# A change to a kernel

A Trainium2 kernel in raw Bass. Each change is traced through the code before it is run; then its result is given, and at the end why.

## The inputs

From the reference program:

~~~python
D_MODEL = 1024
BATCH = 1
SEQ = 256
DEPTH = 1
HEAD_DIM = 64
BRANCH_WIDTH = D_MODEL // 2
N_BRANCHES = 4
N_HEADS = BRANCH_WIDTH // HEAD_DIM
SSM_HEADS = N_HEADS
SSM_GROUPS = 2
SSM_STATE = 128
SSM_CONV = 4
SSM_CHUNK = 256
SSM_BC = SSM_GROUPS * SSM_STATE
SSM_CONV_DIM = BRANCH_WIDTH + 2 * SSM_BC
MOBA_BLOCK = 256
MOBA_TOPK = 3
MOBA_Q_CHUNK = 64
FOX_Q_BLOCK = 128
SWA_WINDOW = 128
SWA_KV_HEADS = 2
REL_BUCKETS = 32
REL_MAX_EXACT = REL_BUCKETS // 2
REL_MAX_DISTANCE = 1024
N_BIAS_HEADS = 2 * N_HEADS
D_FF = 256 * math.ceil(8 * D_MODEL / 3 / 256)
NORM_EPS = 1e-6
SPLIT_SIZES = (
    BRANCH_WIDTH,
    SSM_CONV_DIM,
    SSM_HEADS,
    3 * BRANCH_WIDTH,
    3 * BRANCH_WIDTH,
    N_HEADS,
    BRANCH_WIDTH,
    2 * SWA_KV_HEADS * HEAD_DIM,
    N_BRANCHES * D_MODEL,
)
D_IN_PROJ = sum(SPLIT_SIZES)
SPLIT_POINTS = [int(v) for v in np.cumsum(SPLIT_SIZES)[:-1]]
CHUNK = 64
Q_BLOCK = 128
N_MIX_HEADS = D_MODEL // HEAD_DIM
RWKV_DECAY_LORA = 64
def setup_inputs(seed=0):
    out = dict(first_inputs(seed))
    for name, value in second_inputs(seed + 1).items():
        if name != "x":
            out[name + "_2"] = value
    return out
def setup_inputs(seed=0):
    import zlib
    import numpy as np
    out = dict(_drawn_inputs(seed))
    spreads = {}
    factors = {'conv_b': 3.3,
     'sinks': 2.795,
     'rwkv_w2_2': 6.622,
     'rwkv_a0_2': 4.159,
     'rwkv_k_k_2': 118.866,
     'rwkv_k_a_2': 3.15,
     'rwkv_gn_g_2': 15.496,
     'rwkv_gn_b_2': 39.949,
     'mla_q_norm_g_2': 8.0,
     'mla_kv_norm_g_2': 8.0,
     'mla_q_qk_g_2': 8.0,
     'mla_k_qk_g_2': 8.0,
     'gdn_o_norm_g_2': 13.124,
     'ln_ffn_g_2': 3.564,
     'rwkv_r_k_2': 4.069}
    for name, (base, spread) in spreads.items():
        noise = np.random.default_rng([zlib.crc32(name.encode()), seed]).standard_normal(out[name].shape)
        drawn = base * np.exp(spread * noise) if base else spread * noise
        out[name] = jnp.asarray(drawn.astype(out[name].dtype))
    for name, factor in factors.items():
        out[name] = (out[name] * factor).astype(out[name].dtype)
    return out
~~~

## The kernel

This version passes the check below. Parts that the changes do not touch are left out, as marked.

~~~python
from contextlib import ExitStack
import concourse.bass as bass
from concourse import mybir
F32 = mybir.dt.float32
F32R = mybir.dt.float32r
I32 = mybir.dt.int32
ALU = mybir.AluOpType
ACT = mybir.ActivationFunctionType
AX_X = mybir.AxisListType.X
P = 128
S = 256
TT = S // P
D = 1024
KD = D // P
# ... lines 15 to 26 left out
LEVELS = 7
# ... lines 28 to 41 left out
JOBS = [("in1", i, j) for i in range(11) for j in range(2)]
JOBS += [("gate", i, j) for i in range(8) for j in range(2)]
# ... lines 44 to 50 stand in the diff
SPLIT_IN2 = 3
SPLIT = ("in1", "branch", "out1", "ffn1", "down1", "out2", "ffn2", "down2")
PIECE = 2048
PIECES = [(n, i, j) for n, i, w in CHUNKS if n in SPLIT or (n == "in2" and i < SPLIT_IN2)
# ... lines 55 to 57 left out
PIECE_AT = {p: k for k, p in enumerate(PIECES)}
GATE_PIECE = 2 * 512
GATE_PIECES = [(i, j) for i in range(8) for j in range(4)]
# ... lines 61 to 76 left out
P2COL, NP2 = columns(PARAMS2)
# ... lines 78 to 90 left out
    return sum(1 for p in PIECES[:PIECE_AT[kind, index, j] + 1] if p[0] in counted)
def norm_fills(n):
    return [(("norm", n, b), 4 + b) for b in range(4)]
def ring(names, banks, start=0):
    return [(name, banks[(start + k) % len(banks)]) for k, name in enumerate(names)]
HIGH = [4, 5, 6, 7]
ALL8 = [4, 5, 6, 7, 0, 1, 2, 3]
FILLS = norm_fills(0) + [(("table",), 4)]
# ... lines 99 to 106 left out
HALVES = [(0, 1), (2, 3), (4, 5)]
BY_B, BY_K = [[(kind, g) for both in HALVES for g in both] for kind in ("by_b", "by_k")]
# ... lines 109 to 112 left out
BETWEEN = {("rw", 1): [("av", 0), ("av", 1)], ("rw", 2): [("gq_r", 0), ("gq_r", 1)], ("rw", 3): [("gk_r", 0), ("gk_r", 1)],
           ("rw", 4): [("decay", g) for g in range(3)], ("rw", 5): [("beta", 0), ("beta", 1)],
           ("rw", 6): [("g_e",), ("g_k",)] + [("gkk", g) for both in HALVES for g in both],
           ("gd", 1): [("st",), ("gqk", 0), ("gqk", 1)], ("gd", 2): [("sa", 1), ("gqk", 2), ("gqk", 3)],
# ... lines 117 to 122 stand in the diff
        out += [(fam, "p", lv, g) for g in range(3)] + BETWEEN.get((fam, lv), [])
        out += [(fam, "t" if lv < LEVELS - 1 else "tt", lv, g) for g in range(3)] + AFTER.get((fam, lv), [])
# ... lines 125 to 134 stand in the diff
FILL_USES = []
_seen = [0] * 8
for _name, _b in FILLS:
    FILL_USES.append(_seen[_b])
    _seen[_b] += 1
def build(nc, x, weights, params, params2, consts, tables, rel_bias, norm_final, positions, table_dram, out):
    with ExitStack() as ctx:
        def sb(name, shape, dt=F32):
            return ctx.enter_context(nc.sbuf_tensor(name, shape, dt))
        sems = {}
        def sem(name):
            if name not in sems:
                sems[name] = ctx.enter_context(nc.semaphore(name))
            return sems[name]
        places = {}
        def placed(name, shape):
            places[name] = (nc.sbuf_base + 31) // 32 * 32
            return sb(name, shape)
        def over(name, place, at, shape):
            return nc.alloc_sbuf_tensor_at(name, [P] + shape, F32R, offset=places[place] + 4 * at)
        rings = [placed(f"weights{i}", [P, SLOT]) for i in range(NRING)]
        RING_LOW = [over(f"RING_LOW{i}", f"weights{i}", 0, [SLOT]) for i in range(NRING)]
        X = sb("X", [P, TT, D])
        HN = placed("HN", [P, TT, D])
# ... lines 159 to 165 stand in the diff
        STAT = sb("STAT", [P, 64])
        SM8 = placed("SM8", [P, 1792])
        DECAY_PARTS = over("DECAY_PARTS", "SM8", 1280, [512])
        PICK = [placed(f"PICK{i}", [P, NH]) for i in range(2)]
        PICK = [over(f"PICK_PARTS{i}", f"PICK{i}", 0, [NH]) for i in range(2)]
# ... lines 171 to 176 stand in the diff
        IN2_HIGH, IN2_LOW = over("IN2_HIGH", "ARENA", 11008, [KD, S]), over("IN2_LOW", "ARENA", 13056, [KD, S])
        W_HIGH = [[over(f"W_HIGH{b}{i}", "ARENA", at, [PIECE]) for i, at in enumerate(ats)]
# ... lines 179 to 202 left out
        P2 = BIAS[:, :, :].rearrange("p a b -> p (a b)")
# ... lines 204 to 206 left out
        def level_mask(lv, n=4):
# ... lines 208 to 242 left out
        A3, KK, GM, BON, GG, LW, G3, E3, T3 = [area(2816 + 768 * i, 3, S) for i in range(9)]
        GZ = area(9728, 12, S)
        GQ, GK, GV, GGT = [GZ[:, 3 * i:3 * i + 3, :] for i in range(4)]
        GKB = area(12800, 3, S)
        GKE, GQD, GKD = [area(13568 + 384 * i, 3, P) for i in range(3)]
        BTk, KTk, GKT = [HN[:, 0, 384 * i:384 * (i + 1)] if i < 2 else area(14720, 384) for i in range(3)]
        VT = HN[:, 1, 0:768].rearrange("p (c w) -> p c w", c=2)
        GVT = area(15104, 2, 384)
        GSQ = [GKB, area(13568, 3, S)]
        STRICT = {"rw": area(15872, NM, P), "gd": area(8192, NM, P)}
        CORNERS = area(15104, NM, HD)
        YE, YQ = area(15872, 3, S), area(16640, 3, S)
# ... lines 255 to 257 left out
        UM, VD = {"rw": UMR, "gd": UMG}, {"rw": VDR, "gd": VDG}
# ... lines 259 to 272 left out
        SQQ = area(19520, 8, QK)
# ... lines 274 to 280 stand in the diff
            return BK[FILLS[FILL_AT[name]][1]]
        def job_bank(job):
            return BK[JOB_AT[job] % 4]
        def fill_arrived(eng, name):
            eng.wait_ge(sem("fills_written"), FILL_AT[name] + 1)
            return bank_of(name)
        def fill_out(ins, name):
            ins.then_inc(sem(f"fill_out{FILLS[FILL_AT[name]][1]}"), 1)
        def wait_fill_out(eng, name):
            f = FILL_AT[name]
            eng.wait_ge(sem(f"fill_out{FILLS[f][1]}"), FILL_USES[f] + 1)
        def job_arrived(eng, job):
            eng.wait_ge(sem("jobs_written"), JOB_AT[job] + 1)
            return job_bank(job)
        def job_out(ins, job):
            ins.then_inc(sem(f"job_out{JOB_AT[job] % 4}"), 1)
        def wait_job_out(eng, job):
            j = JOB_AT[job]
            eng.wait_ge(sem(f"job_out{j % 4}"), j // 4 + 1)
        def piece_parts(k):
            kind, i, _ = PIECES[k]
# ... lines 302 to 325 left out
        def wait_piece_used(eng, k):
# ... lines 327 to 329 left out
            elif kind in ("ffn1", "ffn2", "in1", "in2"):
                eng.wait_ge(sem("jobs_written"), JOB_AT[kind, i, j] + 1)
            elif kind == "branch":
                eng.wait_ge(sem("jobs_written"), JOB_AT[kind, i, 2 * j + 1] + 1)
            elif kind in ("out1", "out2"):
                eng.wait_ge(sem("jobs_written"), JOB_AT[kind, i, 1] + 1)
            elif PIECES[k + 1:k + 2] and PIECES[k + 1][0] == kind:
                eng.wait_ge(sem(kind + "_pieces_read"), pieces_before(kind, i, j, (kind,)))
            else:
                eng.wait_ge(sem("fills_written"), FILL_AT[kind, 3] + 1)
# ... lines 340 to 345 left out
        def wait_gate_piece_used(eng, p):
            i, j = GATE_PIECES[p]
            if j == 3:
                eng.wait_ge(sem("jobs_written"), JOB_AT["gate", i, 1] + 1)
# ... lines 350 to 363 left out
        def _(sp):
# ... lines 365 to 371 stand in the diff
                if k == 0:
                    sp.wait_ge(sem("x0_in"), 16)
                if k == 1:
                    sp.wait_ge(sem("consts_in"), 16 * 3)
                src = weights[OFFSET[k]:OFFSET[k + 1]].rearrange("(p n) -> p n", p=P)
                if k == 0:
                    to, src = [a.rearrange("p (k n) -> p k n", k=KD) for a in (rings[0][:, 0:width], src)]
                    sp.dma_start(to[:, :, 0:256], src[:, :, 0:256]).then_inc(sem("first_weights_in"), 16)
                    sp.dma_start(to[:, :, 256:384], src[:, :, 256:384]).then_inc(sem("weights_in0"), 16)
                    continue
                if k == 2:
                    sp.dma_start(NF[:, :], norm_final).then_inc(sem("late_in"), 16)
                    sp.dma_start(POS[:, :], positions).then_inc(sem("late_in"), 16)
                sp.dma_start(rings[k % NRING][:, 0:width], src).then_inc(sem(f"weights_in{k % NRING}"), 16)
            for b in range(4):
                wait_fill_out(sp, ("down2", b))
# ... lines 388 to 390 left out
            sp.wait_ge(sem("out_stored"), 16 * 4)
# ... lines 392 to 411 left out
        def _(pe):
            state = {"fill": 0, "job": 0, "operand": None}
            def wait_operand(k):
                if state["operand"] is not None:
                    if k % 2 == 0:
                        wait_fill_out(pe, (*state["operand"], k // 2))
                    if k == KD - 1:
                        state["operand"] = None
            def open_fill(name):
                f = state["fill"]
                assert FILLS[f][0] == name, (FILLS[f], name)
                b = FILLS[f][1]
                if FILL_USES[f]:
                    pe.wait_ge(sem(f"fill_out{b}"), FILL_USES[f])
                return BK[b]
# ... lines 427 to 432 left out
            def close_fill(ins):
                state["fill"] += 1
                ins.then_inc(sem("fills_written"), 1)
            def open_job(job):
                j = state["job"]
                assert JOBS[j] == job, (JOBS[j], job)
                if j >= 4:
                    pe.wait_ge(sem(f"job_out{j % 4}"), j // 4)
                return BK[j % 4]
            def close_job(ins):
                state["job"] += 1
                ins.then_inc(sem("jobs_written"), 1)
            def chunk(kind, i, k, n):
# ... lines 446 to 453 stand in the diff
            def keep_running(n):
                j = state["job"]
                if j >= 4:
                    pe.wait_ge(sem(f"job_out{j % 4}"), j // 4)
                for _ in range(n):
                    pe.matmul(BK[j % 4][:, 0:P], ident, ident, start=True, stop=True)
            def norm_transposes(n, meanwhile):
# ... lines 461 to 464 left out
                for tt in range(TT):
                    keep_running(meanwhile[tt])
                    pe.wait_ge(sem(f"hn{tt}_ready"), n + 1)
                    for b in range(4):
# ... lines 469 to 474 left out
                        if tt == TT - 1:
                            ins.then_inc(sem("fills_written"), 1)
# ... lines 477 to 482 left out
            def product3(o, left, right, first=True, last=True, at=0):
                n = len(left[0])
                for k in range(n):
                    wait_operand(at + k)
                    for a, b in ((0, 0), (0, 1), (1, 0)):
                        ins = pe.matmul(o, left[a][k], right[b][k], start=(first and k == 0 and a + b == 0),
                                        stop=(last and k == n - 1 and a == 1))
                return ins
# ... lines 491 to 501 left out
            def f_job(kind, i, j):
                w = chunk(kind, i, KD, 4 * P)
                o = open_job((kind, i, j))
                for t in range(2):
                    ins = product_f(o[:, t * S:(t + 1) * S], w, (2 * j + t) * P)
                close_job(ins)
# ... lines 508 to 535 left out
            first = (FIRST_HIGH, FIRST_LOW)
# ... lines 537 to 539 left out
            for n, low in enumerate(("first_low_by_pool", "first_low_by_dve")):
                pe.wait_ge(sem(low), 1)
                ks = range(4 * n, 4 * n + 4)
# ... lines 543 to 742 left out
            def down(kind, high, low, nk, ready, fills):
# ... lines 744 to 747 left out
                def part(c, k, b):
                    t, (tt, dc) = 2 * c + k, divmod(b, 2)
                    w = split_piece(kind, c // 2, c % 2)
                    return product3(o[b][:, :], [[part[:, t, tt * P:(tt + 1) * P]] for part in (high, low)],
                                    [[part[:, k, dc * 512:(dc + 1) * 512]] for part in w],
                                    first=(t == 0), last=(t == nk - 1))
# ... lines 754 to 846 left out
            def row_sums(o, src):
                for c in range(2):
                    for t in range(3):
                        ins = pe.matmul(o[32 * c:32 * c + 32, :], HEADS[:, 32 * t:32 * t + 32], src[:, t, c * P:(c + 1) * P],
                                        start=(t == 0), stop=(t == 2))
                return ins
# ... lines 853 to 898 left out
            spread_rows([("kk_r", 0), ("kk_r", 1)], KROWS)
# ... lines 900 to 910 stand in the diff
                o = open_fill(name)
# ... lines 912 to 927 left out
            for spots in head_pairs("by_b"):
# ... lines 929 to 932 left out
                for q in range(2):
                    for o, n, m, c, h in spots:
                        pb, t = place(h)
                        a = c * P + q * HD
                        ins = pe.matmul(o[q * HD:(q + 1) * HD, n * S + P:(n + 1) * S], A3[pb:pb + HD, t, a:a + HD],
# ... lines 938 to 951 stand in the diff
                    pb, t = place(h)
# ... lines 953 to 957 left out
            def removed_values():
                for g in range(6):
                    wait_fill_out(pe, ("by_k", g))
                for c in range(2):
                    wait_fill_out(pe, ("v_T", c))
# ... lines 963 to 1077 left out
            def delta_after(lv):
# ... lines 1079 to 1081 left out
                elif lv == 2:
                    wait_fill_out(pe, ("sa", 1))
# ... lines 1084 to 1107 left out
            def inverse(fam, part, after=None):
                um, vd, turn = UM[fam], VD[fam], 0 if fam == "rw" else 1
                for lv in range(1, LEVELS - 1):
                    for g in range(3):
                        pe.wait_ge(sem("masked_by_pool"), 15 * turn + 3 * (lv - 1) + g + 1)
                        if lv == 1:
                            pe.wait_ge(sem("inverse_started"), 3 * turn + g + 1)
# ... lines 1115 to 1119 left out
                    for g in range(3):
                        wait_fill_out(pe, (fam, "p", lv, g))
                        if lv > 1:
                            pe.wait_ge(sem("turned_by_dve"), 15 * turn + 3 * (lv - 2) + g + 1)
# ... lines 1124 to 1129 stand in the diff
                    for n in range(4):
                        ins = pe.matmul(o[HD:P, n * HD:(n + 1) * HD], STRICT[fam][0:HD, 4 * g + n, HD:P], TMC[0:HD, 4 * g + n, :],
# ... lines 1132 to 1137 stand in the diff
                    o = open_fill((fam, "tt", LEVELS - 1, g))
                    for n in range(4):
# ... lines 1140 to 1150 stand in the diff
                wait_fill_out(pe, ("av", c))
            solve(("sa", 0), "rw", RR, 0)
            inverse("gd", delta_between, delta_after)
            wait_inverse("gd")
            for name in (("gv_T", 0), ("gv_T", 1), ("gk_T",)):
# ... lines 1156 to 1162 stand in the diff
                    if k == 0:
                        assert open_job(("out2", dc, tt)) is o
                        state["job"] += 1
# ... lines 1166 to 1172 stand in the diff
                elif k == 3 and tt == TT - 1:
                    ins.then_inc(sem("first_halves"), 1)
# ... lines 1175 to 1194 left out
            outputs([("o", 0), ("o", 1)], [(SA, GAT)], lambda t: GQD[:, t, :], ST)
# ... lines 1196 to 1201 stand in the diff
            for k in range(4, KD):
# ... lines 1203 to 1215 left out
            def hidden_tile(o, n, w, t, ks):
                return product3(o[:, n * S:(n + 1) * S], [[part[:, k, t * P:(t + 1) * P] for k in ks] for part in w],
                                [[part[:, k, :] for k in ks] for part in (OVER_HT, OVER_HN)],
                                first=(ks[0] == 0), last=(ks[-1] == KD - 1), at=ks[0])
# ... lines 1220 to 1254 left out
        def staged(job):
            if job == ("in2", 6, 0):
                return area(24320, 512)
            return (area(15872, 2, 512) if job[0:2] == ("in2", 4) else STG)[:, STAGED[job] % 2, :]
        @block.scalar
        def _(act):
# ... lines 1261 to 1300 left out
            def scale_second(m):
                act.wait_ge(sem("token_scales"), 2 * TOKEN_NORMS[m] + 2)
                src, scale = (HN, TWO_SCALES[:, 1, 1:2]) if m == 2 else (X, RSTD[:, 1:2])
                act.activation(HN[:, 1, 512:D], src[:, 1, 512:D], ACT.Copy, scale=scale).then_inc(sem("hn1_second"), 1)
            def split_high(k):
                if k >= len(PIECES):
                    return
                kind, i, _ = PIECES[k]
                slot, turn = weight_slots(kind, i)
                act.wait_ge(sem(f"weights_in{slot}"), 16 * turn)
# ... lines 1311 to 1316 left out
                elif PIECES[k] in FIRST_HIDDEN:
                    wait_piece_used(act, PIECE_AT["out2", 1, 0])
                elif PIECES[k] == ("ffn2", 1, 0):
                    act.wait_ge(sem("first_hidden_read"), 1)
                elif PIECES[k] == ("in1", 2, 0):
                    wait_piece_used(act, PIECE_AT["in1", 0, 0])
                elif k >= 2 and kind != "out2" and PIECES[k] != ("in1", 1, 0):
                    wait_piece_used(act, k - 2)
                act.activation(like_source(piece_parts(k)[0], k), piece_source(k), ACT.Copy).then_inc(sem("pieces_high"), 1)
# ... lines 1326 to 1334 left out
            def stage(job, reader):
                o = job_arrived(act, job)
                n = len(stage_readers)
# ... lines 1338 to 1344 stand in the diff
                if p >= len(GATE_PIECES):
                    return
                slot, turn = weight_slots("gate", GATE_PIECES[p][0])
                act.wait_ge(sem(f"weights_in{slot}"), 16 * turn)
                if p >= 2:
                    wait_gate_piece_used(act, p - 2)
                high, _, src = gate_parts(p)
                act.activation(high, src, ACT.Copy).then_inc(sem("gate_high"), 1)
            def conv_tap(n, release=True):
                job, half, _ = conv_tile(n)
# ... lines 1355 to 1362 left out
                    ins = act.activation(ACC[:, n % 2, :], src, ACT.Identity, bias=bias, scale=w[3])
# ... lines 1364 to 1370 stand in the diff
                act.wait_ge(sem("conv_sum"), n + 1)
                act.activation(TH[:, n % 2, :], ACC[:, n % 2, :], ACT.Tanh).then_inc(sem("conv_tanh"), 1)
# ... lines 1373 to 1381 left out
            def take_fill(name, dst, n, scale=1.0, rows=P):
                o = fill_arrived(act, name)
                fill_out(act.activation(dst, o[0:rows, 0:n], ACT.Copy, scale=scale), name)
            def flat(t):
                return t.rearrange("p a b -> p (a b)")
# ... lines 1387 to 1423 left out
            for tt in range(TT):
                o = job_arrived(act, ("in1", 10, tt))
                act.activation(SILZ[:, tt, :], o[:, :], ACT.Tanh, scale=0.5).then_inc(sem("z_tanh"), 1)
# ... lines 1427 to 1602 left out
            act.activation(LO[:, 1, :], LO[:, 1, :], ACT.Tanh, scale=0.5).then_inc(sem("lora_by_act"), 1)
# ... lines 1604 to 1623 left out
            act.activation(BETA, BETA, ACT.Tanh, scale=0.5).then_inc(sem("beta_tanh"), 1)
# ... lines 1625 to 1658 left out
            conv_tap(15)
# ... lines 1660 to 1686 stand in the diff
                    for g in range(3):
                        take_fill((fam, "p", lv, g), flat(PMC[:, 4 * g:4 * g + 4, :]), 256)
# ... lines 1689 to 1691 left out
                for g in range(3):
# ... lines 1693 to 1705 stand in the diff
                        take_fill(("av", c), RR[:, c, :], 384, -1.0)
                elif lv == 5:
# ... lines 1708 to 1712 left out
                    for q in range(2):
                        half = slice(q * HD, (q + 1) * HD)
# ... lines 1715 to 1721 left out
            def delta_between(lv):
# ... lines 1723 to 1729 stand in the diff
                    take_fill(("y", 1), YE[:, 2, :], S)
                elif lv == 3:
                    act.wait_ge(sem("decayed_by_pool"), 4)
                    for c in range(2):
                        take_fill(("gv_T", c), GVT[:, c, :], 384)
                    take_fill(("gk_T",), GKT, 384)
# ... lines 1736 to 1742 stand in the diff
            take_fill(("sa", 0), SA[:, 0, :], 384)
            inverse("gd", delta_between, delta_after)
# ... lines 1745 to 1750 left out
                act.activation(flat(GQ[:, a:b, :]), o[:, 0:(b - a) * S], ACT.Square).then_inc(sem("o_squares"), 1)
# ... lines 1752 to 1758 stand in the diff
            for tt in range(TT):
# ... lines 1760 to 1780 left out
        def _(dve):
# ... lines 1782 to 1788 left out
            def flat(t):
                return t.rearrange("p a b -> p (a b)")
# ... lines 1791 to 1850 left out
            def conv_taps(n):
                job, half, _ = conv_tile(n)
                w, _ = conv_weights(n)
# ... lines 1854 to 1865 left out
            def conv_out(n):
                dve.wait_ge(sem("conv_tanh"), n + 1)
                dve.scalar_tensor_tensor(out=conv_tile(n)[2], in0=TH[:, n % 2, :], scalar=1.0, in1=ACC[:, n % 2, :],
                                         op0=ALU.add, op1=ALU.mult).then_inc(sem("conv_done"), 1)
# ... lines 1870 to 2325 left out
            conv_taps(15)
# ... lines 2327 to 2337 stand in the diff
            dve.transpose(at[:, :, HD:P], at[:, :, 0:HD]).then_inc(sem("masks_turned"), 1)
            fill_arrived(dve, ("v_T", 1))
            for q in range(2):
                half = slice(q * HD, (q + 1) * HD)
# ... lines 2342 to 2346 left out
                link(dve.tensor_tensor(um, at, level_mask(0) if fam == "rw" else um, ALU.mult))
# ... lines 2348 to 2354 left out
            def turn(fam, lv, g):
# ... lines 2356 to 2362 left out
            def inverse(fam, part, after=None):
                for lv in range(1, LEVELS - 1):
# ... lines 2365 to 2367 left out
                    for g in range(3):
                        turn(fam, lv, g)
# ... lines 2370 to 2375 stand in the diff
                    dve.memset(UM[fam][HD:P, 4 * g:4 * g + 4, :], 0.0).then_inc(sem("halves_zeroed"), 1)
            def rwkv_between(lv):
# ... lines 2378 to 2410 left out
                elif lv == 6:
# ... lines 2412 to 2416 left out
                    dve.wait_ge(sem("first_masks_by_pool"), 2)
# ... lines 2418 to 2423 stand in the diff
                    r = rhs[:, 1, :].rearrange("p (t q w) -> p q t w", q=2, w=HD)[:, par]
                    src = o[:, 0:3 * HD].rearrange("p (t w) -> p t w", t=3)
                    fill_out(dve.tensor_tensor(r, r, src, ALU.subtract), (name, par))
            def inner_products(gs):
                dve.wait_ge(sem("decayed_by_pool"), 1)
                for g in gs:
                    m = GAT[:, 2 * g:2 * g + 2, :]
# ... lines 2431 to 2437 stand in the diff
                        ins = dve.tensor_scalar(ST[:, t, :], o[:, t * HD:(t + 1) * HD], GM[:, t, P - 1:P], EGC[:, t:t + 1],
# ... lines 2439 to 2452 left out
                elif lv == 4:
                    wait_fill_out(dve, ("gn_ss",))
                    dve.reciprocal(NROWS, NROWS).then_inc(sem("norm_rows"), 1)
                    for t in range(3):
# ... lines 2457 to 2463 stand in the diff
                    wait_fill_out(dve, ("av", 1))
                    subtract_state("r1", RR)
                elif lv == 4:
                    dve.wait_ge(sem("y2_split"), 1)
                    for name, a, b in ((("gn_r", 0), 0, 2), (("gn_r", 1), 2, 3)):
                        o = fill_arrived(dve, name)
# ... lines 2470 to 2489 stand in the diff
                    ins = dve.tensor_tensor(dst[:, 2 * g:2 * g + 2, :], o[:, :, q, :],
# ... lines 2491 to 2494 left out
            split_low(PIECE_AT["out2", 0, 0])
            o = fill_arrived(dve, ("gst",))
# ... lines 2497 to 2502 stand in the diff
                dve.wait_ge(sem("o_squares"), name[1] + 1)
                for n, t in enumerate(tiles):
                    ins = dve.scalar_tensor_tensor(out=GKB[:, t, :], in0=o[:, n * S:(n + 1) * S], scalar=prm2("o_norm"),
# ... lines 2506 to 2509 left out
            wait_fill_out(dve, ("o", 1))
# ... lines 2511 to 2522 stand in the diff
                dve.wait_ge(sem("y2_ready"), 2 + tiles[-1])
                dve.sem_inc(sem(f"fill_out{FILLS[FILL_AT[name]][1]}"), 1)
            last_low(2)
            wait_piece_used(dve, PIECE_AT["out2", 1, 0])
# ... lines 2527 to 2556 left out
        def _(pool):
# ... lines 2558 to 2657 left out
def kernel(**inputs):
# ... lines 2659 to 2676 left out
    r, k, v, zw_za, zg, lat, gd = np.split(w2, np.cumsum([384, 384, 384, 128, 128, 416]), axis=1)
    rw = np.concatenate([zw_za, zg, k, v, r], axis=1)
# ... lines 2679 to 2682 left out
        "gate": lambda i: k_tiles(splits["gate"][:, i * 512:(i + 1) * 512]),
# ... lines 2684 to 2709 left out
    for lv in range(LEVELS):
# ... lines 2711 to 2738 left out
    after = np.where(key >= t, 0.0, NEG)
# ... lines 2740 to 2759 left out
~~~

## The check

Each version is built for the chip and then run in the instruction-level simulator with its race detector on. The run must end, and the outputs must be finite and agree with the reference within bounds. A version can fail by a data race, a semaphore race, a deadlock, NaN or inf, wrong values, a read of memory that it has not written, or a refusal by the build. The simulator fills memory that was never written with NaN and refuses most reads of bytes that still belong to an earlier tile. The race detector takes semaphore waits and drains, with what follows from them, as order. Queue order serves between TensorE's matmuls and transposes, except in the row-tile case below; on another engine it does not order a compute instruction's write after an earlier compute instruction's read, whatever the distance. It also counts as data races, when nothing orders them, two engines on one PSUM bank and 32-partition quadrant, reads included; two matmuls from different row tiles of one tiling mode into one bank and quadrant; and two Pool instructions in which different Q7 cores both read or both write the same 16 partitions, the cores being counted from each operand's start partition. A wait on an engine's compute instruction covers its earlier compute instructions. Most reads of SBUF or PSUM bytes last written under another tensor's name are refused, padding included.

## Change 1, to the kernel above

~~~diff
--- before.py
+++ after.py
@@ -44,7 +44,7 @@
 JOBS += [("branch", i, j) for i in range(4) for j in range(4)]
 JOBS += [("out1", i, j) for i in range(2) for j in range(2)]
 JOBS += [("ffn1", i, j) for i in range(FF1_CHUNKS) for j in range(2)]
-JOBS += [("in2", i, j) for i in range(7) for j in range(3 if i == 3 else 2)]
+JOBS += [("in2", i, j) for i in range(7) for j in range({3: 3, 6: 1}.get(i, 2))]
 JOBS += [("out2", i, j) for i in range(2) for j in range(2)]
 JOBS += [("ffn2", i, j) for i in range(FF2_CHUNKS) for j in range(2)]
 JOB_AT = {j: k for k, j in enumerate(JOBS)}
@@ -117,6 +117,8 @@
            ("gd", 3): [("gn_mean", 0), ("gn_mean", 1), ("gqk", 4), ("gqk", 5)]}
 AFTER = {("gd", 1): [("r1", 0), ("r1", 1)], ("gd", 2): [("y", 0), ("y", 1)],
          ("gd", 3): [("gv_T", 0), ("gv_T", 1), ("gk_T",), ("gn_ss",)], ("gd", 4): [("gn_r", 0), ("gn_r", 1)]}
+GATE_FILL = {"rw": ("gate", 1), "gd": ("gate", 2)}
+GATE_BANK = JOB_AT["in2", 6, 0] % 4
 def inverse_fills(fam):
     out = []
     for lv in range(1, LEVELS):
@@ -125,10 +127,13 @@
     return out
 POST = [("du", 0), ("gst",), ("gr1", 0), ("gr1", 1), ("du", 1), ("o", 0), ("o", 1), ("o_ss",),
         ("o_r", 0), ("o_r", 1)]
-FILLS += [(("kk_r", 0), 5), (("kk_r", 1), 6), (("bonus", 0), 7), (("bonus", 1), 4), (("g_ss",), 5),
+FILLS += [(("kk_r", 0), 5), (("kk_r", 1), 6), (("bonus", 0), 7), (("bonus", 1), 4),
           (("b_T",), 6), (("k_T",), 7), (("v_T", 0), 4), (("v_T", 1), 6)]
-FILLS += list(zip(BY_B, (7, 4, 3, 0, 6, 7))) + [(("yM_T",), 4)]
-FILLS += ring(BY_K + inverse_fills("rw") + [("sa", 0)] + inverse_fills("gd"), [3, 0, 1, 5, 6, 7, 4, 2])
+FILLS += list(zip(BY_B, (7, 4, 3, 0, 6, 7))) + [(("g_ss",), 5), (("gate", 0), GATE_BANK), (("yM_T",), 4)]
+_lists = [BY_K + inverse_fills("rw"), [("sa", 0)] + inverse_fills("gd")]
+_banks = ring(_lists[0] + _lists[1], [3, 0, 5, 6, 7, 4, 2])
+FILLS += _banks[:len(_lists[0])] + [(GATE_FILL["rw"], GATE_BANK)]
+FILLS += _banks[len(_lists[0]):] + [(GATE_FILL["gd"], GATE_BANK)]
 FILLS += ring(POST, HIGH)
 FILLS += norm_fills(3) + [(("down2", b), 4 + b) for b in range(4)]
 FILL_AT = {name: k for k, (name, _) in enumerate(FILLS)}
@@ -159,7 +164,7 @@
         HT = placed("HT", [P, KD, S])
         PRM = sb("PRM", [P, NP1])
         CST = sb("CST", [P, NC])
-        NF = sb("NF", [P, D])
+        NF = placed("NF", [P, D])
         RELB = sb("RELB", [32, 2 * NH])
         POS = sb("POS", [P, TT], I32)
         BIAS = placed("BIAS", [P, 16, S])
@@ -171,6 +176,8 @@
         negident = sb("negident", [P, P])
         one_minus_mu = sb("one_minus_mu", [P, 11])
         ARENA = placed("ARENA", [P, 26112])
+        Y_RW_AT = (P2COL["uq"][0] + 7) // 8 * 8
+        Y_RW_LOW, Y_MLA_LOW = over("Y_RW_LOW", "BIAS", Y_RW_AT, [3, S]), over("Y_MLA_LOW", "NF", 0, [2, S])
         OVER_HT, OVER_HN = over("OVER_HT", "HT", 0, [KD, S]), over("OVER_HN", "HN", 0, [KD, S])
         MIX_LOW = over("MIX_LOW", "ARENA", 17408, [KD, S])
         FIRST_HIGH, FIRST_LOW = over("FIRST_HIGH", "BIAS", 0, [KD, S]), over("FIRST_LOW", "BIAS", KD * S, [KD, S])
@@ -274,7 +281,11 @@
         QTm, KTm = area(20288, MH, S), area(21312, MH, S)
         COS, SIN, ROT = area(22336, TT, 16), area(22368, TT, 16), area(19520, 4, 128)
         YM = NF[:, 0:512].rearrange("p (t w) -> p t w", t=TT)
-        YT2 = HT
+        Y_RW = P2[:, Y_RW_AT:Y_RW_AT + 3 * S].rearrange("p (t w) -> p t w", t=3)
+        Y_MLA = NF[:, 0:512].rearrange("p (t w) -> p t w", t=2)
+        Y_GD = HT[:, 5:8, :]
+        def y2_low(k):
+            return Y_RW_LOW[:, k, :] if k < 3 else Y_MLA_LOW[:, k - 3, :] if k < 5 else OVER_HT[:, k, :]
         HF2 = area(24576, 2, 512)
         BK = [ctx.enter_context(nc.psum_tensor(f"bank{i}", [P, 512], F32)) for i in range(8)]
         def bank_of(name):
@@ -365,7 +376,9 @@
             for k, (kind, i, width) in enumerate(CHUNKS):
                 if k >= NRING:
                     was, n = CHUNKS[k - NRING][0:2]
-                    if (was, n, 0) in PIECE_AT:
+                    if (was, n) == ("in2", 6):
+                        sp.wait_ge(sem("fills_written"), FILL_AT[GATE_FILL["gd"]] + 1)
+                    elif (was, n, 0) in PIECE_AT:
                         sp.wait_ge(sem("pieces_split"), max(PIECE_AT[p] for p in PIECES if p[:2] == (was, n)) + 1)
                     else:
                         sp.wait_ge(sem("jobs_written"), max(JOB_AT[j] for j in JOBS if j[:2] == (was, n)) + 1)
@@ -446,8 +459,8 @@
                 slot, turn = weight_slots(kind, i)
                 pe.wait_ge(sem(f"weights_in{slot}"), 16 * turn)
                 return rings[slot][:, 0:k * n].rearrange("p (k n) -> p k n", k=k)
-            def product_f(o, w, a, n=P):
-                for k in range(KD):
+            def product_f(o, w, a, n=P, ks=range(KD)):
+                for k in ks:
                     wait_operand(k)
                     ins = pe.matmul(o, w[:, k, a:a + n], HT[:, k, :], start=(k == 0), stop=(k == KD - 1))
                 return ins
@@ -900,11 +913,8 @@
             f_job("in2", 5, 1)
             pe.wait_ge(sem("heads_done"), NP + MH)
             head_sums([("bonus", 0), ("bonus", 1)], T3, "rw_squares", 2)
-            f_job("in2", 6, 0)
-            pe.wait_ge(sem("gdn_squares"), 2)
-            o = open_fill(("g_ss",))
-            row_sums(o[:, 0:P], GSQ[0])
-            close_fill(row_sums(o[:, P:2 * P], GSQ[1]))
+            last_chunk = chunk("in2", 6, KD, 512)
+            close_job(product_f(open_job(("in2", 6, 0))[:, 0:S], last_chunk, 0))
             pe.wait_ge(sem("rw_factors"), 1)
             pe.wait_ge(sem("factors_by_pool"), 1)
             for name, src in ((("b_T",), A3), (("k_T",), K3)):
@@ -938,14 +948,18 @@
                                         ARENA[pb:pb + HD, 3584 + t * S + a:3584 + t * S + a + P], start=True, stop=True)
                         if q == 1 and n == 1:
                             close_fill(ins)
-            f_job("in2", 6, 1)
+            pe.wait_ge(sem("gdn_squares"), 2)
+            o = open_fill(("g_ss",))
+            row_sums(o[:, 0:P], GSQ[0])
+            close_fill(row_sums(o[:, P:2 * P], GSQ[1]))
+            wait_job_out(pe, ("in2", 6, 0))
+            close_fill(product_f(open_fill(("gate", 0))[:, 0:S], last_chunk, P))
             o = open_fill(("yM_T",))
             for j in range(2):
                 for tt in range(TT):
                     ins = pe.transpose(o[:, j * S + tt * P:j * S + (tt + 1) * P],
                                        YM[:, tt, j * P:(j + 1) * P], ident)
             close_fill(ins)
-            wait_job_out(pe, ("in2", 6, 0))
             both = ARENA[:, 2048:2048 + 2 * 1536].rearrange("p (q w) -> p q w", q=2)
             for spots in head_pairs("by_k"):
                 for o, n, m, c, h in spots:
@@ -1124,6 +1138,10 @@
                         close_fill(block_products(open_fill((fam, "t", lv, g)), g, um, PMC))
                     if after:
                         after(lv)
+                gate = GATE_FILL[fam]
+                wait_fill_out(pe, ("gate", gate[1] - 1))
+                gate_out, first, second = bank_of(gate)[:, 0:S], 2, 2 if fam == "rw" else 5
+                product_f(gate_out, last_chunk, (gate[1] + 1) * P, ks=range(first))
                 for g in range(3):
                     wait_fill_out(pe, (fam, "t", LEVELS - 2, g))
                     o = open_fill((fam, "p", LEVELS - 1, g))
@@ -1132,6 +1150,8 @@
                                         start=True, stop=True)
                     close_fill(ins)
                 part(LEVELS - 1)
+                if fam == "gd":
+                    product_f(gate_out, last_chunk, (gate[1] + 1) * P, ks=range(first, second))
                 for g in range(3):
                     wait_fill_out(pe, (fam, "p", LEVELS - 1, g))
                     pe.wait_ge(sem("turned_by_dve"), 15 * turn + 12 + g + 1)
@@ -1140,11 +1160,12 @@
                         ins = pe.matmul(o[0:HD, n * HD:(n + 1) * HD], PMC[HD:P, 4 * g + n, :], um[HD:P, 4 * g + n, :],
                                         start=True, stop=True)
                     close_fill(ins)
+                assert FILLS[state["fill"]][0] == gate
+                close_fill(product_f(gate_out, last_chunk, (gate[1] + 1) * P, ks=range(second, KD)))
             def wait_inverse(fam):
                 for g in range(3):
                     wait_fill_out(pe, (fam, "tt", LEVELS - 1, g))
                 pe.wait_ge(sem("halves_zeroed"), 3 if fam == "rw" else 6)
-            wait_job_out(pe, ("in2", 6, 1))
             inverse("rw", rwkv_between)
             wait_inverse("rw")
             for c in range(2):
@@ -1156,7 +1177,8 @@
                 wait_fill_out(pe, name)
             solve(("du", 0), "gd", GVT, 0)
             for b in range(4):
-                pe.wait_ge(sem(f"fill_out{b}"), sum(bank == b for _, bank in FILLS))
+                if b != GATE_BANK:
+                    pe.wait_ge(sem(f"fill_out{b}"), sum(bank == b for _, bank in FILLS))
             def out2(dc, tt, ks):
                 o = job_bank(("out2", dc, tt))
                 for k in ks:
@@ -1166,7 +1188,7 @@
                     j, n = divmod(k, 4)
                     w = split_piece("out2", dc, j)
                     pe.wait_ge(sem("y2_split"), max(2, k - 2))
-                    ins = product3(o[:, :], [[part[:, k, tt * P:(tt + 1) * P]] for part in (OVER_HN, OVER_HT)],
+                    ins = product3(o[:, :], [[part[:, tt * P:(tt + 1) * P]] for part in (OVER_HN[:, k, :], y2_low(k))],
                                    [[part[:, n, :]] for part in w], first=(k == 0), last=(k == KD - 1), at=k)
                 if k == KD - 1:
                     ins.then_inc(sem("jobs_written"), 1)
@@ -1196,6 +1218,7 @@
             out2(1, 0, range(4))
             pe.wait_ge(sem("o_squares"), 2)
             close_fill(row_sums(open_fill(("o_ss",))[:, 0:P], GQ))
+            wait_fill_out(pe, GATE_FILL["gd"])
             out2(1, 1, range(4))
             pe.wait_ge(sem("norm_rows"), 4)
             spread_rows([("o_r", 0), ("o_r", 1)], KROWS)
@@ -1338,7 +1361,8 @@
                 if n >= 2:
                     act.wait_ge(sem(stage_readers[n - 2][0]), stage_readers[n - 2][1])
                 stage_readers.append(reader)
-                act.activation(staged(job), o[:, :], ACT.Copy)
+                n = S if job == ("in2", 6, 0) else 2 * S
+                act.activation(staged(job)[:, 0:n], o[:, 0:n], ACT.Copy)
                 return o
             stage_readers = []
             def gate_high(p):
@@ -1364,7 +1388,7 @@
                 else:
                     ins = act.activation(ACC[:, n % 2, :], src, ACT.Copy, scale=w[3])
                 ins.then_inc(sem("conv_tap"), 1)
-                if half and release:
+                if (half or job == ("in2", 6, 0)) and release:
                     act.wait_ge(sem("conv_tap"), n + 1)
                     act.sem_inc(sem(f"job_out{JOB_AT[job] % 4}"), 1)
             def conv_tanh(n):
@@ -1660,27 +1684,26 @@
             act.wait_ge(sem("conv_done"), 14)
             for src, dst in zip((GQ, GK), GSQ):
                 act.activation(dst[:, :, :], src[:, :, :], ACT.Square).then_inc(sem("gdn_squares"), 1)
+            take_fill(("b_T",), BTk, 384)
+            take_fill(("k_T",), KTk, 384)
             conv_tanh(14)
+            for c in range(2):
+                take_fill(("v_T", c), VT[:, c, :], 384)
             conv_tanh(15)
             conv_tap(16)
-            take_fill(("b_T",), BTk, 384)
-            take_fill(("k_T",), KTk, 384)
-            for c in range(2):
-                take_fill(("v_T", c), VT[:, c, :], 384)
+            def gate_tanh(n):
+                o = fill_arrived(act, ("gate", n))
+                act.activation(GGT[:, n, :], o[:, 0:S], ACT.Tanh, scale=0.5).then_inc(sem("gg_tanh"), 1)
             for g in range(6):
-                if g == 2:
-                    act.activation(GGT[:, 0, :], job_bank(("in2", 6, 0))[:, S:2 * S], ACT.Tanh, scale=0.5)\
-                        .then_inc(sem("gg_tanh"), 1)
-                elif g == 4:
+                if g == 4:
                     conv_tanh(16)
                 o = fill_arrived(act, ("by_b", g))[:, :].rearrange("p (n q w) -> p n q w", n=2, q=2)
                 act.activation(STRICT["rw"][:, 2 * g:2 * g + 2, :], o[:, :, 1, :], ACT.Copy).then_inc(sem("strict_by_act"), 1)
                 fill_out(act.activation(MB[:, 2 * g:2 * g + 2, :], o[:, :, 0, :], ACT.Copy), ("by_b", g))
             row_roots(("g_ss",), GROWS, 2 * P, 1.0, 0)
             act.activation(SPARE, SMALL[0], ACT.Tanh)
-            o = job_arrived(act, ("in2", 6, 1))
-            act.activation(flat(GGT[:, 1:3, :]), o[:, :], ACT.Tanh, scale=0.5).then_inc(sem("gg_tanh"), 1)
-            take_fill(("yM_T",), flat(YT2[:, 3:5, :]), 512)
+            gate_tanh(0)
+            take_fill(("yM_T",), flat(Y_MLA), 512)
             def inverse(fam, part, after=None):
                 turn = 0 if fam == "rw" else 1
                 for lv in range(1, LEVELS - 1):
@@ -1693,13 +1716,14 @@
                     o = fill_arrived(act, (fam, "p", LEVELS - 1, g))
                     fill_out(act.activation(flat(PMC[HD:P, 4 * g:4 * g + 4, :]), o[HD:P, 0:256], ACT.Copy),
                              (fam, "p", LEVELS - 1, g))
-                part(LEVELS - 1)
                 act.wait_ge(sem("turned_by_dve"), 15 * turn + 15)
                 act.activation(VD[fam][HD:P, :, :], UM[fam][HD:P, :, :], ACT.Copy).then_inc(sem("halves_by_act"), 1)
+                part(LEVELS - 1)
                 for g in range(3):
                     o = fill_arrived(act, (fam, "tt", LEVELS - 1, g))
                     fill_out(act.activation(flat(VD[fam][0:HD, 4 * g:4 * g + 4, :]), o[0:HD, 0:256], ACT.Copy, scale=-1.0),
                              (fam, "tt", LEVELS - 1, g))
+                gate_tanh(turn + 1)
             def rwkv_between(lv):
                 if lv == 1:
                     for c in range(2):
@@ -1723,7 +1747,7 @@
                 if lv == 2:
                     take_fill(("sa", 1), SA[:, 1, :], 384)
                 elif lv == 4:
-                    act.activation(OVER_HN[:, 3:5, :], YT2[:, 3:5, :], ACT.Copy).then_inc(sem("y2_high"), 1)
+                    act.activation(OVER_HN[:, 3:5, :], Y_MLA, ACT.Copy).then_inc(sem("y2_high"), 1)
             def delta_after(lv):
                 if lv == 2:
                     take_fill(("y", 0), flat(YE[:, 0:2, :]), 512)
@@ -1736,7 +1760,7 @@
                     row_roots(("gn_ss",), NROWS, P, 1.0 / HD, 1)
                 elif lv == 5:
                     act.wait_ge(sem("y2_ready"), 1)
-                    act.activation(OVER_HN[:, 0:3, :], YT2[:, 0:3, :], ACT.Copy).then_inc(sem("y2_high"), 1)
+                    act.activation(OVER_HN[:, 0:3, :], Y_RW, ACT.Copy).then_inc(sem("y2_high"), 1)
                     split_high(out2)
             out2 = PIECE_AT["out2", 0, 0]
             inverse("rw", rwkv_between)
@@ -1752,7 +1776,7 @@
             row_roots(("o_ss",), KROWS, P, 1.0 / HD, 0)
             for t in range(3):
                 act.wait_ge(sem("y2_ready"), 2 + t)
-                act.activation(OVER_HN[:, 5 + t, :], YT2[:, 5 + t, :], ACT.Copy).then_inc(sem("y2_high"), 1)
+                act.activation(OVER_HN[:, 5 + t, :], Y_GD[:, t, :], ACT.Copy).then_inc(sem("y2_high"), 1)
             for k in range(out2 + 3, out2 + 6):
                 split_high(k)
             norm_gains(3, (0, 1))
@@ -2327,11 +2351,11 @@
             conv_out(14)
             conv_out(15)
             conv_taps(16)
-            dve.wait_ge(sem("gg_tanh"), 1)
-            job_out(dve.scalar_tensor_tensor(out=GGT[:, 0, :], in0=GGT[:, 0, :], scalar=1.0,
-                                             in1=job_bank(("in2", 6, 0))[:, S:2 * S], op0=ALU.add, op1=ALU.mult),
-                    ("in2", 6, 0))
-            conv_out(16)
+            def gate_factor(n):
+                dve.wait_ge(sem("gg_tanh"), n + 1)
+                m = GGT[:, n, :]
+                fill_out(dve.scalar_tensor_tensor(out=m, in0=m, scalar=1.0, in1=bank_of(("gate", n))[:, 0:S],
+                                                  op0=ALU.add, op1=ALU.mult), ("gate", n))
             eyes = bc(EYES.unsqueeze(1), [P, 4, HD])
             dve.wait_ge(sem("selectors_by_act"), 1)
             at = prm2("levels", P, 4 * P).rearrange("p (l w) -> p l w", l=4)
@@ -2370,6 +2394,7 @@
                     if after:
                         after(lv)
                 part(LEVELS - 1)
+            def zero_halves(fam):
                 dve.wait_ge(sem("halves_by_act"), 1 if fam == "rw" else 2)
                 for g in range(3):
                     fill_arrived(dve, (fam, "tt", LEVELS - 1, g))
@@ -2418,6 +2443,9 @@
                     for g in range(3):
                         wait_fill_out(dve, ("gkk", 2 * g + 1))
                         start_inverse("gd", g)
+                        if g == 0:
+                            zero_halves("rw")
+                    gate_factor(1)
             def subtract_state(name, rhs):
                 for par in range(2):
                     o = fill_arrived(dve, (name, par))
@@ -2431,7 +2459,9 @@
                     o = fill_arrived(dve, ("gqk", g))[:, 0:2 * P].rearrange("p (n w) -> p n w", n=2)
                     fill_out(dve.tensor_tensor(m, o, m, ALU.mult), ("gqk", g))
             def delta_between(lv):
-                if lv == 1:
+                if lv == 6:
+                    zero_halves("gd")
+                elif lv == 1:
                     dve.wait_ge(sem("decay_exp"), 3)
                     o = fill_arrived(dve, ("st",))
                     for t in range(3):
@@ -2457,7 +2487,7 @@
                         dve.scalar_tensor_tensor(out=YE[:, t, :], in0=YE[:, t, :], scalar=prm2("gn_g", t),
                                                  in1=GG[:, t, :], op0=ALU.mult, op1=ALU.mult)
                     dve.wait_ge(sem("y2_high"), 1)
-                    dve.tensor_tensor(OVER_HT[:, 3:5, :], YT2[:, 3:5, :], OVER_HN[:, 3:5, :].bitcast(F32), ALU.subtract)\
+                    dve.tensor_tensor(Y_MLA_LOW[:, :, :], Y_MLA, OVER_HN[:, 3:5, :].bitcast(F32), ALU.subtract)\
                         .then_inc(sem("y2_split"), 1)
             def delta_after(lv):
                 if lv == 1:
@@ -2470,20 +2500,18 @@
                         e = flat(YE[:, a:b, :])
                         fill_out(dve.tensor_tensor(e, e, o[:, 0:(b - a) * S], ALU.mult), name)
                         wait_fill_out(dve, name)
-                    dve.tensor_tensor(YT2[:, 0:3, :], YE[:, :, :], BON[:, :, :], ALU.add).then_inc(sem("y2_ready"), 1)
+                    dve.tensor_tensor(Y_RW, YE[:, :, :], BON[:, :, :], ALU.add).then_inc(sem("y2_ready"), 1)
                 elif lv == 5:
                     dve.wait_ge(sem("y2_high"), 2)
-                    dve.tensor_tensor(OVER_HT[:, 0:3, :], YT2[:, 0:3, :], OVER_HN[:, 0:3, :].bitcast(F32), ALU.subtract)\
+                    dve.tensor_tensor(Y_RW_LOW[:, :, :], Y_RW, OVER_HN[:, 0:3, :].bitcast(F32), ALU.subtract)\
                         .then_inc(sem("y2_split"), 1)
             for g in range(3):
                 dve.wait_ge(sem("strict_by_act"), 2 * g + 2)
                 start_inverse("rw", g)
+            conv_out(16)
             wait_fill_out(dve, ("g_ss",))
             dve.reciprocal(GROWS, GROWS).then_inc(sem("norm_rows"), 1)
-            dve.wait_ge(sem("gg_tanh"), 2)
-            job_out(dve.scalar_tensor_tensor(out=flat(GGT[:, 1:3, :]), in0=flat(GGT[:, 1:3, :]), scalar=1.0,
-                                             in1=job_bank(("in2", 6, 1))[:, :], op0=ALU.add, op1=ALU.mult),
-                    ("in2", 6, 1))
+            gate_factor(0)
             for g in range(6):
                 o = fill_arrived(dve, ("by_k", g))[:, :].rearrange("p (n q w) -> p n q w", n=2, q=2)
                 for q, dst, mask in ((1, SK, "strict"), (0, MK, "incl")):
@@ -2497,6 +2525,7 @@
             fill_out(dve.tensor_copy(flat(ST), o[:, 0:3 * HD]), ("gst",))
             wait_fill_out(dve, ("gv_T", 1))
             subtract_state("gr1", GVT)
+            gate_factor(2)
             split_low(PIECE_AT["out2", 1, 0])
             for name, tiles in ((("o", 0), (0, 1)), (("o", 1), (2,))):
                 o = fill_arrived(dve, name)
@@ -2511,12 +2540,12 @@
             dve.reciprocal(KROWS, KROWS).then_inc(sem("norm_rows"), 1)
             def last_low(t):
                 dve.wait_ge(sem("y2_high"), 3 + t)
-                dve.tensor_tensor(OVER_HT[:, 5 + t, :], YT2[:, 5 + t, :], OVER_HN[:, 5 + t, :].bitcast(F32), ALU.subtract)\
+                dve.tensor_tensor(OVER_HT[:, 5 + t, :], Y_GD[:, t, :], OVER_HN[:, 5 + t, :].bitcast(F32), ALU.subtract)\
                     .then_inc(sem("y2_split"), 1)
             for name, tiles in ((("o_r", 0), (0, 1)), (("o_r", 1), (2,))):
                 o = fill_arrived(dve, name)
                 for n, t in enumerate(tiles):
-                    ins = dve.tensor_tensor(YT2[:, 5 + t, :], GKB[:, t, :], o[:, n * S:(n + 1) * S], ALU.mult)
+                    ins = dve.tensor_tensor(Y_GD[:, t, :], GKB[:, t, :], o[:, n * S:(n + 1) * S], ALU.mult)
                     ins.then_inc(sem("y2_ready"), 1)
                     if t:
                         last_low(t - 1)
~~~

### Trace

1. Hunks in order.
   - JOBS: in2 chunk 6 keeps one job.
   - FILLS: gate fills 0, 1 and 2 on GATE_BANK; g_ss moves after by_b; the ring drops bank 1.
   - NF becomes placed. Y_RW_LOW goes over BIAS from "uq", Y_MLA_LOW over NF.
   - Y_RW, Y_MLA, Y_GD and y2_low replace YT2.
   - SP: in2 chunk 6's slot waits for the gd gate fill.
   - product_f takes ks.
   - PE: half job ("in2", 6, 0), g_ss moved, gate fills split around the last inverse level, waits on ("in2", 6, 1) and bank 1 changed, out2 reads y2_low.
   - ACT: stage width S, release by conv_tap, gate_tanh, halves_by_act before part.
   - DVE: gate_factor, zero_halves split out, conv_out(16) later, new Y targets.

2. Which bank is GATE_BANK? Jobs before in2 are 22 + 16 + 16 + 4 = 58, plus 2·FF1_CHUNKS. ("in2", 6, 0) is the 14th in2 job, so its index is 71 + 2F. The FF1_CHUNKS line is left out. D_FF is 2816, and a gated 5632 columns in chunks of 512 gives F = 11, index 93, bank 1. The new ring [3, 0, 5, 6, 7, 4, 2] omits exactly bank 1, and BY_B uses 7, 4, 3, 0, 6, 7, which agrees. out2 then takes jobs 94 to 97: banks 2, 3, 0, 1.

3. Does the PE open order match FILLS? Bonus, b_T/k_T, v_T, by_b, g_ss, gate 0, yM_T and by_k occur in that order in both. Gate rw closes after the rw "tt" fills and before ("sa", 0); gate gd closes after the gd "tt" fills and before POST. The assertion on `FILLS[state["fill"]][0] == gate` agrees.

4. Is bank 1 free at each gate fill? Gate 0 follows `wait_job_out(pe, ("in2", 6, 0))`. conv_tap(16) now supplies that release, after its own wait on conv_tap 17, which also covers the earlier stage copy. Gate 1 follows wait_fill_out of gate 0, and gate 2 that of gate 1. Job 97 opens bank 1 after wait_fill_out of the gd gate; open_job also wants job_out1 ≥ 24, and jobs 1, 5, …, 93 number 24. The tanh and the factor read one bank from two engines, but gg_tanh orders ACT before DVE, and fill_out comes from DVE.

5. The removed open of job 94 used to prove that bank 2's job 90 was out. What covers the ring's first bank 2 fill, ("rw", "p", 1, 0)? PE waits gdn_squares 2 before g_ss. ACT issues those squares after conv_done 14, hence after the taps of in2 chunk 4, and a wait on an engine's compute instruction covers its earlier compute instructions.

6. Do the split gate groups accumulate correctly? rw runs k = 0–1, then 2–7; gd runs 0–1, 2–4, 5–7. Only k = 0 has start and only k = 7 has stop. The Trainium skill's PSUM page says that a first_mm clears bits over a whole bank by quadrant; no other fill sits in bank 1 meanwhile, so the partial sums survive. Columns are P, 2P and 3P, the three gate tiles, with tile 0 kept for conv 16. The job's unused second half is not read: stage copies 256 columns.

7. Do HT and the weight slot live long enough? The gate products read HT until the end of the gd inverse. Y_RW and Y_MLA no longer land there. Y_GD is written after gate_factor(2), which waits gg_tanh 3, which follows the finished gate 2 fill. SP refills the slot of in2 chunk 6 only after that fill. Nothing visible in the gd inverse needs that later chunk: split_high(out2) at level 5 uses out2 chunk 0, which takes an earlier slot.

8. New names. ACT writes Y_MLA over YM's bytes from the yM_T bank, and fills_written orders the PE reads of YM first. DVE writes Y_MLA_LOW after y2_high 1; Y_RW_LOW after y2_high 2, each element over its own source as before. PE reads the low parts by the names that wrote them, after y2_split ≥ 2. For k ≥ 5 it reads OVER_HT after y2_split k − 2. Y_RW takes 768 columns from "uq" rounded up to 8. The column table is left out; two 128-row tiles of 384 would be 768 columns, so a spill of at most seven could touch a neighbour. The printed lines show no live neighbour.

9. Can the new order deadlock? In rw level 6, DVE calls zero_halves("rw") after gkk 1 only, while PE must open tt 0, 1, 2. Seven banks back these are g_k, gkk 0 and gkk 1, the last being exactly the one waited for. ACT signals halves_by_act before part(6), needing only turned 15. gate_factor(1) waits gg_tanh 2, which ACT sends after the tt takes; PE finishes that gate without further DVE help. In gd, zero_halves is delta_between(6), and no level 6 fills lie between.

10. The early part: ACT takes b_T and k_T before conv_tanh(14), and v_T before conv_tanh(15). DVE stands at conv_out(14) meanwhile. Would PE need DVE past that? b_T needs rw_factors, whose DVE lines lie in an omitted stretch; no printed line puts it later than conv_out(14). conv_tanh(16) at g = 4 needs conv_sum 17, sent before start_inverse, so the later conv_out(16) does not close a cycle.

11. g_ss reads GSQ later. Are its bytes (12800–14336) overwritten in between? GKB, GKE and GQD share them, and these derive from the normalised q and k, after g_ss roots. Their writers are left out.

12. gate_factor(2) writes GGT[:, 2, :] on DVE; the ("o", 1) product probably reads it on DVE (its in1 is left out). Does a wait lie between? fill_arrived and o_squares trace back to gr1, issued before gate_factor(2), so neither proves that write. split_low's body is left out and other DVE instructions stand between. The vector page warns that DRAIN is not visibility, though one intervening op removed the measured stale read. The check names write-after-read as unordered by the queue on other engines. This read-after-write remains the weakest point, unproved as a fault.

13. Weighing: banks, counts, accumulation, names and lifetimes close. The riskiest new access is bank 1's reuse by out2(1, 1), closed by `wait_fill_out(pe, GATE_FILL["gd"])`. The leftover doubts are the GGT read-after-write and the omitted column table. The forecast is that the version passes, with a data race as the likeliest failure.

Verdict before the run: it passes the check (chance of passing: 69 in 100).

### Result

The version failed with a data race.

~~~text
RaceCondition: Single-core race (core 0)
READ(ARENA) without proper synchronization with prior op WRITE(ARENA) which is DVE instruction #833, but this READ is only synchronized with DVE instructions through #832.
Prior Instruction I-10304 : DVE TensorScalarPtr wait:S[gg_tanh]>=3 out=[dt.float32@ARENA_set+12544:[[26112, 128], [1, 256]]] in=[dt.float32@ARENA_set+12544:[[26112, 128], [1, 256]], 1, dt.float32@bank1_set:[[512, 128], [1, 256]]] op0=AluOpType.add reverse0=False op1=AluOpType.mult reverse1=False apply_transpose=False is_tensor_scalar_addr=False is_scalar_tensor_tensor=True is_tensor_tensor_scan=False negate_second_output=False  update:S[fill_out1]++1
Current Instruction I-10313 : DVE TensorScalarPtr wait:S[o_squares]>=2 out=[dt.float32@ARENA_set+13312:[[26112, 128], [1, 256]]] in=[dt.float32@bank6_set:[[512, 128], [1, 256]], dt.float32@BIAS_set+73:[[4096, 128], [1, 1]], dt.float32@ARENA_set+12544:[[26112, 128], [1, 256]]] op0=AluOpType.mult reverse0=False op1=AluOpType.mult reverse1=False apply_transpose=False is_tensor_scalar_addr=False is_scalar_tensor_tensor=True is_tensor_tensor_scan=False negate_second_output=False  update:S[fill_out6]++1
Prior Instruction Traceback:
  File
~~~

## Trying a fix

Step 12 found it. Address 12544 is `GGT[:, 2, :]`: I-10304 is `gate_factor(2)`, DVE instruction #833, and I-10313 is the ("o", 1) product writing `GKB[:, 2, :]` at 13312. The read is ordered only through #832. DVE needs its own bank 1 release, `fill_out1`, before that loop.

~~~diff
--- before.py
+++ after.py
@@ -2528,4 +2528,5 @@
             gate_factor(2)
             split_low(PIECE_AT["out2", 1, 0])
+            wait_fill_out(dve, GATE_FILL["gd"])
             for name, tiles in ((("o", 0), (0, 1)), (("o", 1), (2,))):
                 o = fill_arrived(dve, name)
~~~

The wait counts the increment carried by `gate_factor(2)` itself, so the write is complete before either output product reads `GGT`. The instruction is already issued and needs nothing later from DVE, so no cycle arises. Gates 0 and 1 are covered by DVE waits on its own `gn_r` releases. No count or space changes. The remaining risk is a second fault in the new Y areas or in out2, which the first stop could hide. Chance of passing: 85 in 100.

The patched version passed the check.

The run confirms that one DVE wait on the gate 2 release removes the race, with no deadlock or second fault behind it; it was not run on a chip. The patch cures the fault and keeps the whole change. The ("o", 0) product, whose tiles likely need only gates 0 and 1, waits too. A wait inside the loop, for ("o", 1) alone, would also serve; no run tested that.

## Why change 1 failed

The check's rule decides: waits and drains give order, while among compute instructions queue order serves only between TensorE's matmuls and transposes, except in the row-tile case. Before the change, gate tiles 1 and 2 were produced early, and the removed `wait_job_out(pe, ("in2", 6, 1))` carried that write into the PE work after it. The removal alone would not have exposed the read, because DVE's own waits on its `gn_r` releases also came after the old place of the write. Now `gate_factor(2)` stands after those waits, and no wait that covers it comes before the ("o", 1) product.

Whether a chip is harmed is unclear: the Trainium skill's VectorE page says DRAIN does not make a same-engine read-after-write safe, yet one intervening DVE op removed the measured staleness.

The trace in hindsight. Step 12 reached the right pair, then left it as "the weakest point, unproved as a fault". It noted that the check names write-after-read as unordered and treated read-after-write as open. The check's wording settles both. With the gr1 chain ending before `gate_factor(2)`, no printed wait covered the write.

The omitted `in1` was no real obstacle, because `Y_GD` is `GKB` times o_r, so the gate most plausibly entered in the ("o", ...) product. Step 12 used the intervening instructions to soften the verdict, but they bear on the chip's measured behaviour, not on the detector.

Step 1 listed the changed wait on ("in2", 6, 1), yet no step compared the old place of the tile 2 factor, before DVE's `gn_r` waits, with its new place after them. Step 13 then named bank 1's reuse as the riskiest access. Step 2's bank agrees with the bank and semaphore in the message. Step 11's doubt is no second fault, since the patched version differs from the failing one only by the one wait.

To carry over. When a change moves a DVE write later, whether or not it also removes a wait, find, for each later DVE read of those bytes, a drain between the two or a wait before the read that covers an increment carried by a DVE compute instruction at or after the write, directly or through another engine. Under this check DVE issue order is no substitute, even with other DVE instructions in between.
